# A change to a kernel

A Trainium2 kernel in Tile. Each change is traced through the code before it is run; then its result is given, and at the end why.

## The inputs

From the reference program:

~~~python
D_MODEL = 1024
BATCH = 1
SEQ = 512
DEPTH = 2
DEC_BATCH = 8
DEC_SEQ = 1
PAST_LEN = 2048
PAGE_SIZE = 128
N_META = 16
N_A_LAYERS = DEPTH // 2
N_B_LAYERS = DEPTH - N_A_LAYERS
SSM_EXPAND = 2
D_INNER = SSM_EXPAND * D_MODEL
SSM_HEAD_DIM = 64
SSM_HEADS = D_INNER // SSM_HEAD_DIM
SSM_GROUPS = 4
SSM_HEADS_PER_GROUP = SSM_HEADS // SSM_GROUPS
SSM_STATE = 128
D_CONV = 4
CONV_DIM = D_INNER + 2 * SSM_GROUPS * SSM_STATE
IN_PROJ_DIM = 2 * D_INNER + 2 * SSM_GROUPS * SSM_STATE + SSM_HEADS
SSD_CHUNK = 128
DIFF_HEADS = 8
DIFF_QK_DIM = 64
DIFF_V_DIM = 2 * DIFF_QK_DIM
ROT_DIM = DIFF_QK_DIM // 4
ROPE_THETA = 500000.0
Q_BLOCK = 128
D_FF = ((8 * D_MODEL + 3 * 256 - 1) // (3 * 256)) * 256
DEEPNORM_ALPHA = (2 * DEPTH) ** 0.25
DEEPNORM_BETA = (8 * DEPTH) ** -0.25
NORM_EPS = 1e-5
kernel_name = "yoco_mamba2_diffattn_decoder_step"
~~~

The reference program's inputs, by name, type and shape:

~~~text
x_prompt: float32 [1, 512, 1024]
x_sample: float32 [8, 1, 1024]
cache_k: float32 [160, 128, 8, 2, 64]
cache_v: float32 [160, 128, 8, 128]
state_ssm: float32 [1, 8, 32, 64, 128]
state_conv: float32 [1, 8, 3, 3072]
page_table: int32 [8, 16]
meta_tokens: float32 [16, 1024]
a_w_in: float32 [1, 1024, 5152]
a_conv_w: float32 [1, 4, 3072]
a_conv_b: float32 [1, 3072]
a_dt_bias: float32 [1, 32]
a_A_log: float32 [1, 32]
a_D: float32 [1, 32]
a_norm_w: float32 [1, 2048]
a_w_out: float32 [1, 2048, 1024]
kv_w_k: float32 [1024, 1024]
kv_w_v: float32 [1024, 1024]
b_w_q: float32 [1, 1024, 1024]
b_lambda: float32 [1, 4, 64]
b_subln_w: float32 [1, 128]
b_w_o: float32 [1, 1024, 1024]
ffn_w_gate: float32 [2, 1024, 2816]
ffn_w_up: float32 [2, 1024, 2816]
ffn_w_down: float32 [2, 2816, 1024]
ln_mix_w: float32 [2, 1024]
ln_mix_b: float32 [2, 1024]
ln_ffn_w: float32 [2, 1024]
ln_ffn_b: float32 [2, 1024]
~~~

## The kernel

This version passes the check below. Parts that the changes do not touch are left out, as marked.

~~~python
import heapq
import math
from contextlib import ExitStack
import numpy as np
import concourse.bass as bass
import concourse.tile as tile
from concourse import mybir
F32 = mybir.dt.float32
F32R = mybir.dt.float32r
BF16 = mybir.dt.bfloat16
I32 = mybir.dt.int32
AF = mybir.ActivationFunctionType
# ... lines 13 to 16 left out
P = 128
T = 536
NPR = 528
# ... lines 20 to 37 left out
def bc(ap, axis, n):
    a = [list(x) for x in ap.ap]
    a.insert(axis, [0, n])
    return bass.AP(tensor=ap.tensor, offset=ap.offset, ap=a)
# ... lines 42 to 81 left out
        self.busy = False
class Kernel:
    def __init__(self, tc, ins, outs):
        self.tc, self.nc = tc, tc.nc
        self.i, self.o = ins, outs
        self.S = Sched()
        self.S.tc = tc
    def mmr(self, out, l, r, start, stop):
        self.S.t += max(r.free_size(), 256) / 2400.0
        return self.nc.tensor.matmul(out, lhsT=l, rhs=r, start=start, stop=stop)
    def mmf(self, out, l, r, start=True, stop=True, share=1):
        self.S.t += max(4 * r.free_size() / 2400.0, 0.21) / share
        return self.nc.tensor.matmul(out, lhsT=l, rhs=r, start=start, stop=stop)
    def tr(self, out, in_, n):
        self.S.t += 0.11
        return self.nc.tensor.transpose(out, in_, self.ident[:n, :n])
    def ps(self, tag):
        return self.pp.tile([P, 512], F32, tag=tag, name="ps_" + tag)
    def gps(self):
        t = self.ps("g%d" % (self.gi % self.gn))
        self.gi += 1
        return t
    def wplan(self):
        i = self.i
        q = []
        def add(name, m, k0, k1):
            q.append((name, m, k0, k1))
        add("w_dt", 0, 0, 8)
        for m in XBC + list(range(16)):
            add("w_in", m, 0, 8)
        def groups(*gs):
            for g in gs:
                for name, m, parts in g:
                    for k0, k1 in parts:
                        add(name, m, k0, k1)
        groups(*[[("w_out", m, ((8, 16), (0, 8)))] for m in range(8)])
        for l in range(2):
            if l == 1:
                for h in range(8):
                    for w in ("w_k", "w_v", "w_q"):
                        add(w, h, 0, 8)
                for m in range(8):
                    add("w_o", m, 0, 6)
                for m in (0, 4):
                    add("w_o", m, 6, 8)
            for part in range(2):
                for j in range(11):
                    add("w_gate%d" % l, part * 11 + j, 0, 8)
                    add("w_up%d" % l, part * 11 + j, 0, 8)
                for m in range(8):
                    add("w_down%d" % l, m, part * 11, part * 11 + 6)
                    add("w_down%d" % l, m, part * 11 + 6, part * 11 + 11)
        self.wq = q
        self.wload = 0
        self.wsplit = 0
        self.wnext = 0
        self.wt = {}
    def wensure(self, load, split):
        nc = self.nc
        while self.wload < min(load, len(self.wq)):
            name, m, k0, k1 = self.wq[self.wload]
            n = k1 - k0
            mw = 32 if name == "w_dt" else P
            raw = self.wpool.tile([P, 8, P], F32, tag="raw", name="raw", bufs=3)
            if n == 2:
                n = 8
                src = self.i[name][m:m + 4][:, :, k0:k1, :].rearrange("m p k c -> p m (k c)")
                nc.scalar.dma_start(out=raw.rearrange("p (m k) c -> p m (k c)", k=2), in_=src)
            else:
                nc.scalar.dma_start(out=raw[:, :n, :mw], in_=self.i[name][m][:, k0:k1, :])
            self.wt[self.wload] = (raw, n, mw)
            self.wload += 1
        while self.wsplit < min(split, len(self.wq)):
            raw, n, mw = self.wt[self.wsplit]
            hi = self.wpool.tile([P, 8, P], F32R, tag="whi", name="whi", bufs=4)
            lo = self.wpool.tile([P, 8, P], F32R, tag="wlo", name="wlo", bufs=4)
            r = raw[:, :n, :mw]
            nc.scalar.copy(hi[:, :n, :mw], r)
            eng = self.lo_engine()
            eng.tensor_tensor(out=lo[:, :n, :mw], in0=r, in1=hi[:, :n, :mw].bitcast(F32), op=ALU.subtract)
# ... lines 162 to 168 stand in the diff
        i = self.wnext
        self.wnext += n
        self.wensure(i + n, i + n)
        out = [self.wt.pop(i + j) for j in range(n)]
        return out
    def wahead(self, n):
        self.wensure(self.wnext + max(n, 3), self.wnext + n)
    def unit(self, ps, chunks, xk, cols, m=P):
        c0, n = cols
        k = 0
        tot = sum(c[2] for c in chunks)
        for hi, lo, kc, mw in chunks:
            for j in range(kc):
                xh, xl = xk(k)
                xh, xl = xh[:, c0:c0 + n], xl[:, c0:c0 + n]
                self.mmr(ps[:m, :n], hi[:, j, :mw], xh, k == 0, False)
                self.mmr(ps[:m, :n], hi[:, j, :mw], xl, False, False)
                self.mmr(ps[:m, :n], lo[:, j, :mw], xh, False, k == tot - 1)
                k += 1
                if j % 2 == 1:
                    self.S.pump()
        self.S.pump()
    def split(self, hi, lo, x):
        self.nc.scalar.copy(hi, x)
        self.nc.vector.tensor_tensor(out=lo, in0=x, in1=hi.bitcast(F32), op=ALU.subtract)
    def ln_shift(self, m, tv, c0, n):
        V, A = self.nc.vector, self.nc.scalar
        kv = self.stat[0][:, c0:c0 + n]
        if m == 0:
            pk = self.ps(self.lnps[0])
            self.mmf(pk[:, :n], self.ones, tv)
            A.activation(kv, pk[:, :n], AF.Copy, scale=1.0 / P)
        V.tensor_tensor(out=tv, in0=tv, in1=kv, op=ALU.subtract)
    def ln_sum(self, m, tv, c0, n, fast):
        V, A, G = self.nc.vector, self.nc.scalar, self.nc.gpsimd
        sv, qv = (x[:, c0:c0 + n] for x in self.stat[1:])
        E = V if fast else G
        if m == 0:
            A.activation(qv, tv, AF.Square)
            G.tensor_scalar(out=sv, in0=tv, scalar1=1.0, scalar2=0.0, op0=ALU.mult, op1=ALU.add)
        else:
            sq = self.sp.tile([P, 268], F32, tag="sg", name="ln_sq", bufs=2)
            A.activation(sq[:, :n], tv, AF.Square)
            (V if fast == 2 else G).tensor_tensor(out=sv, in0=sv, in1=tv, op=ALU.add)
            E.tensor_tensor(out=qv, in0=qv, in1=sq[:, :n], op=ALU.add)
    def ln(self, t3, s2, q2, li, n, hilo=None, xf_out=None, after=None):
        nc = self.nc
        V, A, G = nc.vector, nc.scalar, nc.gpsimd
        yield 0.9
        pm, pv = (self.ps("c"), self.ps("d")) if n == 8 else (self.ps(self.lnps[0]), self.ps(self.lnps[1]))
        self.mmf(pm[:, :n], self.ones, s2)
        self.mmf(pv[:, :n], self.ones, q2)
        md = self.sp.tile([P, LNW], F32, tag="ln_md", name="ln_md")[:, :n]
        rs = self.sp.tile([P, LNW], F32, tag="ln_rs", name="ln_rs")[:, :n]
        mdi = A.activation(md, pm[:, :n], AF.Copy, scale=1.0 / 1024)
        A.activation(rs, pm[:, :n], AF.Square, scale=1.0 / 1024)
        V.scalar_tensor_tensor(out=rs, in0=pv[:, :n], scalar=1.0 / 1024, in1=rs, op0=ALU.mult, op1=ALU.subtract)
        V.tensor_scalar(out=rs, in0=rs, scalar1=0.0, scalar2=None, op0=ALU.max)
        self.rsqrt(rs, rs, 1.0, mdi)
        for k in range(8):
            if k % 2 == 0:
                t2 = t3[:, k:k + 2, :]
                (G if k >= 4 and n > 8 and not self.tight(li) else V).tensor_tensor(
                    out=t2, in0=t2, in1=bc(md, 1, 2), op=ALU.subtract)
                V.tensor_tensor(out=t2, in0=t2, in1=bc(rs, 1, 2), op=ALU.mult)
            w, b = self.lnw[:, li, k:k + 1], self.lnb[:, li, k:k + 1]
            if hilo is not None:
                hi, lo = hilo(k)
                A.activation(hi, t3[:, k, :], AF.Identity, bias=b, scale=w)
            if xf_out is not None:
                xf = xf_out(k)
            else:
                xf = self.sp.tile([P, LNW], F32, tag="lx", name="ln_xf", bufs=2)[:, :n]
            if (hilo is None and k % 2 == 0) or (self.tight(li) and k in KACT):
                A.activation(xf, t3[:, k, :], AF.Identity, bias=b, scale=w)
            else:
                E1 = V if self.tight(li) else G
                E1.tensor_scalar(out=xf, in0=t3[:, k, :], scalar1=w, scalar2=b, op0=ALU.mult, op1=ALU.add)
            if hilo is not None:
                (V if k % 2 == 0 or self.tight(li) else G).tensor_tensor(out=lo, in0=xf, in1=hi.bitcast(F32), op=ALU.subtract)
# ... lines 249 to 254 left out
    def rsqrt(self, out, in_, scale, after=None):
        A = self.nc.scalar
        p = out.partition_size()
        l = A.activation(out, in_, AF.Ln, bias=self.eps[:p, :], scale=scale)
        e = A.activation(out, out, AF.Exp, scale=-0.5)
# ... lines 260 to 268 left out
    def build(self):
        nc, tc = self.nc, self.tc
        with ExitStack() as ctx:
            self.cp = ctx.enter_context(tc.tile_pool(name="const", bufs=1))
            self.wpool = ctx.enter_context(tc.tile_pool(name="wts", bufs=1))
            self.rp = ctx.enter_context(tc.tile_pool(name="regions", bufs=1))
            self.dp = ctx.enter_context(tc.tile_pool(name="scratch", bufs=1, space=DRAM))
            self.pp = ctx.enter_context(tc.tile_pool(name="psum", bufs=1, space=PSUM))
            self.gi, self.gn = 0, 3
            self.lnps = "ab"
            self.lastexp = None
            self.phase = "mixer"
            self.wplan()
            self.consts()
            with tc.tile_pool(name="mixer", bufs=1, side="right") as mp:
                self.mp = mp
                self.mixer()
            with tc.tile_pool(name="rest", bufs=1, side="right") as sp:
                self.sp = sp
                self.rest()
    def region(self, tag, shape, dt, name):
        if tag == "dA":
            return self.sp.tile(shape, dt, tag=tag, name=name)
        return self.rp.tile(shape, dt, tag=tag, name=name)
    def consts(self):
        nc, i = self.nc, self.i
        cp = self.cp
        def load(name, shape, dt=F32):
            t = cp.tile(shape, dt, name="c_" + name, tag="c_" + name)
            self.later.append((t, i[name]))
            return t
        self.later = []
        self.ident = load("ident", [P, P])
        self.ones = cp.tile([P, P], F32, name="ones", tag="ones")
        nc.gpsimd.memset(self.ones, 1.0)
        self.eps = cp.tile([P, 1], F32, name="eps", tag="eps")
        nc.gpsimd.memset(self.eps, EPS)
        self.lnw = load("ln_w", [P, 4, 8])
        self.lnb = load("ln_b", [P, 4, 8])
        self.pt = cp.tile([1, P], I32, name="pt", tag="pt")
        self.later.append((self.pt, i["page_table"]))
    def mixer(self):
        nc, S, i, mp = self.nc, self.S, self.i, self.mp
        V, A, G = nc.vector, nc.scalar, nc.gpsimd
        xf = self.region("R2", [P, 8, T], F32, "xf")
        self.wensure(1, 0)
        for k in range(0, 8, 2):
            (nc.sync if k % 4 == 0 else nc.scalar).dma_start(out=xf[:, k:k + 2, :], in_=i["xT"][:, k:k + 2, :])
        self.xhi = self.region("R0", [P, 8, T], F32R, "xhi")
        self.xlo = self.region("R1", [P, 8, T], F32R, "xlo")
        self.wensure(3, 1)
        for k in range(8):
            self.split(self.xhi[:, k, :], self.xlo[:, k, :], xf[:, k, :])
        for t_, s_ in self.later:
            nc.sync.dma_start(out=t_, in_=s_)
        def load(name, shape):
            t = mp.tile(shape, F32, name="m_" + name, tag="m_" + name)
            nc.sync.dma_start(out=t, in_=i[name])
            return t
        self.cw = load("conv_w", [P, 24, 4])
        self.cb = load("conv_b", [P, 24])
        cst = mp.tile([P, 24, 3, 8], F32, name="cst", tag="raw", bufs=2)
        nc.sync.dma_start(out=cst, in_=i["state_conv"])
        self.tri = load("tri_le", [P, P])
        self.trig = load("tri_gt", [P, P])
        self.nw = load("norm_w", [P, 16])
        self.rmask = load("rowmask", [P, 2])
        self.Dc = mp.tile([P, 16], F32, name="Dc", tag="Dc")
        d = i["D"]
        for h2 in range(2):
            nc.sync.dma_start(out=self.Dc[64 * h2:64 * h2 + 64, :],
                                in_=bass.AP(tensor=d.tensor, offset=d.offset + h2, ap=[[0, 64], [2, 16]]))
        dtb = mp.tile([P, 32], F32, name="dtb", tag="dtb")
        alb = mp.tile([P, 32], F32, name="alb", tag="alb")
        for t, nm in ((dtb, "dt_bias"), (alb, "A_log")):
            s = i[nm]
            nc.sync.dma_start(out=t, in_=bass.AP(tensor=s.tensor, offset=s.offset, ap=[[0, P], [1, 32]]))
        self.cpre = mp.tile([P, 24, 8], F32, name="cpre", tag="cpre")
        tmp = mp.tile([P, 24, 8], F32, name="ctmp", tag="ctmp")
        V.tensor_tensor(out=self.cpre, in0=cst[:, :, 0, :], in1=bc(self.cw[:, :, 0], 2, 8), op=ALU.mult)
# ... lines 349 to 356 stand in the diff
        self.dtT = mp.tile([32, T], F32, name="dtT", tag="t1", bufs=1)
        self.wahead(2)
        for c0, n in HM:
            ps = self.gps()
            self.unit(ps, ch, xk, (c0, n), m=32)
            A.copy(self.dtT[:, c0:c0 + n], ps[:32, :n])
        self.Bx = self.region("R4a", [P, 4, T], F32, "Bx")
        self.Cx = self.region("R4b", [P, 4, T], F32, "Cx")
        self.xs = [self.region("R2", [P, 8, T], F32, "xs0"), self.region("R3", [P, 8, T], F32, "xs1")]
        self.szE = self.region("R6", [P, 8, T], F32, "szE")
        self.sq = self.cp.tile([P, T], F32, name="sumsq", tag="sumsq")
        self.szs = mp.tile([P, 16, 8], F32, name="szs", tag="szs")
        dtg = S.spawn(self.dt_stage(dtb, alb), 1.5)
        ssd, dec = [], []
        for m in XBC:
            ch = self.wget(1)
            self.wahead(2)
# ... lines 374 to 384 stand in the diff
                prev = ssd[-1] if ssd else None
                ssd.append(self.ssd_group(ci // 4, prev))
                S.spawn(ssd[-1], 5.0)
                dec.append(self.dec_ssm(ci // 4, dec[-1] if dec else None))
                S.spawn(dec[-1], 7.0)
        yhi, ylo = {}, {}
        def part(k):
            hi, lo, j = yhi[k // 4 if k >= 8 else 0], ylo[k // 8], k % 4 if k >= 8 else k
            return hi[:, j, :], lo[:, k % 8, :]
        def split_y(k):
            y = self.xs[k // 8][:, k % 8, :]
            hi, lo = part(k)
            w = self.nw[:, k:k + 1]
            A.activation(hi, y, AF.Copy, scale=w)
            V.scalar_tensor_tensor(out=lo, in0=y, scalar=w, in1=hi.bitcast(F32), op0=ALU.mult, op1=ALU.subtract)
        for m in range(16):
            if m == MSP:
                S.finish(ssd[3])
                S.finish(dec[3])
                yhi[2] = self.region("R4a", [P, 4, T], F32R, "yhi1")
                yhi[3] = self.region("R4b", [P, 4, T], F32R, "yhi2")
                ylo[1] = self.region("R5", [P, 8, T], F32R, "ylo1")
                v = self.xs[1][:, 0:4, NPR:]
                V.tensor_tensor(out=v, in0=v, in1=self.szs[:, 8:12, :], op=ALU.mult)
                for k in range(8, 12):
                    split_y(k)
            if m >= 4 and m % 4 == 0:
                S.finish(ssd[m // 4 - 1])
                for k in range(m - 4, m):
                    self.gate(k)
            ch = self.wget(1)
            self.wahead(2)
            for c0, n in HM:
                ps = self.gps()
                self.unit(ps, ch, xk, (c0, n))
                A.activation(self.szE[:, m % 4, c0:c0 + n], ps[:, :n], AF.Silu)
            if m < 12:
                G.tensor_scalar(out=self.szs[:, m, :], in0=self.szE[:, m % 4, NPR:], scalar1=1.0, scalar2=0.0,
                                op0=ALU.mult, op1=ALU.add)
        for k in range(12, 16):
            self.gate(k, T)
            split_y(k)
        st = mp.tile([P, 16, 8], F32, name="ssq", tag="ctmp")
        v = self.xs[0][:, :, NPR:]
        V.tensor_tensor(out=v, in0=v, in1=self.szs[:, 0:8, :], op=ALU.mult)
        yhi[0] = self.region("R0", [P, 8, T], F32R, "yhi0")
        ylo[0] = self.region("R1", [P, 8, T], F32R, "ylo0")
        for k in range(8):
            split_y(k)
        for r in range(2):
# ... lines 435 to 442 stand in the diff
            ps = self.ps("a")
            self.mmf(ps[:, :n], self.ones, self.sq[:, c0:c0 + n])
            self.rsqrt(self.rrms[:, c0:c0 + n], ps[:, :n], 1.0 / 2048)
# ... lines 446 to 459 stand in the diff
        V, A, G = self.nc.vector, self.nc.scalar, self.nc.gpsimd
        y = self.xs[k // 8][:, k % 8, :n]
        V.tensor_tensor(out=y, in0=y, in1=self.szE[:, k % 4, :n], op=ALU.mult)
        y = y[:, :NPR]
        if k == 0:
            A.activation(self.sq[:, :NPR], y, AF.Square)
# ... lines 466 to 472 stand in the diff
        pt = self.ps("a")
        self.tr(pt[:16, 0:32], self.dtT[:, 0:16], 32)
        for c in range(1, 5):
            self.tr(pt[:, 32 * c:32 * c + 32], self.dtT[:, CH[c][0]:CH[c][0] + P], 32)
        self.tr(pt[:8, 160:192], self.dtT[:, NPR:T], 32)
        small = lambda nm: mp.tile([P, 6, 32], F32, name=nm, tag="dt_" + nm)
        x, dt, a = small("x"), small("dt"), small("a")
        V.memset(x, 0.0)
        for c, p in ((0, 16), (5, 8)):
            V.tensor_tensor(out=x[:p, c, :], in0=pt[:p, 32 * c:32 * c + 32], in1=dtb[:p, :], op=ALU.add)
        V.tensor_tensor(out=x[:, 1:5, :], in0=pt[:, 32:160].rearrange("p (c h) -> p c h", h=32), in1=bc(dtb, 1, 4),
                        op=ALU.add)
        A.activation(alb, alb, AF.Exp)
        e, u, r = small("e"), small("u"), small("r")
        V.scalar_tensor_tensor(out=e, in0=x, scalar=-1.0, in1=x, op0=ALU.mult, op1=ALU.min)
        A.activation(e, e, AF.Exp)
        V.tensor_scalar(out=u, in0=e, scalar1=1.0, scalar2=None, op0=ALU.add)
        A.activation(dt, u, AF.Ln)
        V.tensor_scalar(out=r, in0=u, scalar1=-1.0, scalar2=None, op0=ALU.add)
        V.tensor_tensor(out=e, in0=e, in1=r, op=ALU.subtract)
        V.reciprocal(r, u)
        V.tensor_tensor(out=e, in0=e, in1=r, op=ALU.mult)
        V.tensor_tensor(out=dt, in0=dt, in1=e, op=ALU.add)
        V.scalar_tensor_tensor(out=dt, in0=x, scalar=0.0, in1=dt, op0=ALU.max, op1=ALU.add)
        V.scalar_tensor_tensor(out=a, in0=dt, scalar=-1.0, in1=bc(alb, 1, 6), op0=ALU.mult, op1=ALU.mult)
        self.dt, self.a = dt, a
        yield 8.0
        self.acs, self.dec = mp.tile([P, 5, 32], F32, name="acs", tag="dt_x"), mp.tile([P, 5, 32], F32, name="dec", tag="dt_e")
        ar = a[:, 1:5, :].rearrange("p c h -> p (c h)")
        pb = self.ps("b")
        for s, m in ((0, self.tri), (256, self.trig)):
# ... lines 504 to 513 stand in the diff
        for c in range(4):
            self.mmf(pc[:32, P * c:P * c + P], a[:, c + 1, :], self.tri)
        V.tensor_copy(acsT[:, :16], pd[:32, :16])
        V.tensor_copy(acsT[:, 16:], pc[:32, :])
        self.scr_acs = self.dp.tile([32, NPR], F32, name="scr_acs", tag="scr_acs")
        nc.sync.dma_start(out=self.scr_acs, in_=acsT)
        yield 0.1
    def ssd_group(self, g, prev):
        nc, mp = self.nc, self.mp
        V, A, G = nc.vector, nc.scalar, nc.gpsimd
        while prev is not None and id(prev) not in self.S.done:
            yield 1.0
        xs = lambda i: self.xs[g // 2][:, 4 * (g % 2) + i, :]
        B, C = self.Bx[:, g, :], self.Cx[:, g, :]
        sc = self.scr_acs
        ab = self.region("R5", [P, 8, NPR], F32, "acsb")
        nc.sync.dma_start(out=ab, in_=bass.AP(tensor=sc.tensor, offset=sc.offset + 8 * g * NPR,
                                              ap=[[0, P], [NPR, 8], [1, NPR]]))
        E = self.szE[:, 4:8, :NPR]
        for h2 in range(2):
            nc.sync.dma_start(out=E[64 * h2:64 * h2 + 64], in_=bass.AP(
                tensor=sc.tensor, offset=sc.offset + (8 * g + h2) * NPR, ap=[[0, 64], [2 * NPR, 4], [1, NPR]]))
        yield 7.0
        A.activation(E, E, AF.Exp)
        tot = mp.tile([P, 8, 5], F32, tag="tot", name="tot", bufs=2)
        A.activation(tot, ab[:, :, 15:NPR:128], AF.Exp)
        Sp = None
        v8 = lambda ap: ap.rearrange("p (h d) -> p h d", d=64)
        for c, (c0, n) in enumerate(CH):
            hs = slice(8 * g, 8 * g + 8)
            pa, pb = self.ps("a"), self.ps("b")
            for i in range(4):
                self.tr(pa[:n, P * i:P * i + P], xs(i)[:, c0:c0 + n], P)
            self.tr(pb[:n, P:2 * P], B[:, c0:c0 + n], P)
            self.mmf(pb[:n, :n], B[:, c0:c0 + n], C[:, c0:c0 + n])
            Xdt = mp.tile([P, 512], F32, tag="Xdt", name="Xdt", bufs=1)
            Xde = mp.tile([P, 512], F32, tag="Xde", name="Xde", bufs=1)
            Bt = mp.tile([P, P], F32, tag="Bt", name="Bt", bufs=1)
# ... lines 552 to 569 stand in the diff
                self.mmf(yd[64 * (h % 2):64 * (h % 2) + 64, h // 2, :n], Xdt[:n, 64 * h:64 * h + 64], L[:n, h, :])
            if c > 0:
# ... lines 572 to 586 stand in the diff
                V.tensor_tensor(out=Sn, in0=Sn, in1=pst, op=ALU.add)
            else:
# ... lines 589 to 594 stand in the diff
        V, A, G = nc.vector, nc.scalar, nc.gpsimd
        if g == 0:
            self.scr_rows = self.dp.tile([8, 2080], F32, name="scr_rows", tag="scr_rows")
            dAr = mp.tile([8, 32], F32, name="dAr", tag="dt_u")
            A.activation(dAr, self.a[:8, 5, :], AF.Exp)
            nc.gpsimd.dma_start(out=self.scr_rows[:, 2048:], in_=dAr)
        scr = self.scr_rows
        while prev is not None and id(prev) not in self.S.done:
            yield 1.0
        xs = self.xs[g // 2][:, 4 * (g % 2):4 * (g % 2) + 4, NPR:]
        v8 = lambda ap: ap.rearrange("p (h d) -> p h d", d=64)
        pa = self.ps("e")
        for j in range(4):
            self.tr(pa[:8, P * j:P * j + P], xs[:, j, :], P)
        rows = mp.tile([8, 512], F32, name="rows", tag="dx", bufs=2)
        V.tensor_tensor(out=v8(rows), in0=v8(pa[:8, :]), in1=bc(self.dt[:8, 5, 8 * g:8 * g + 8], 2, 64), op=ALU.mult)
        nc.gpsimd.dma_start(out=scr[:, 512 * g:512 * g + 512], in_=rows)
        if g == 0:
            self.dA = mp.tile([P, 8, 32], F32, name="dA", tag="dA")
            nc.gpsimd.dma_start(out=self.dA, in_=bass.AP(tensor=scr.tensor, offset=scr.offset + 2048,
                                                         ap=[[0, P], [2080, 8], [1, 32]]))
        ysum = mp.tile([P, 512], F32, name="ysum", tag="ysum")
        yield 4.0
        for bq in range(2):
            sts = []
            for j in range(4):
                b = 4 * bq + j
                st = mp.tile([P, 512], F32, tag="st", name="st", bufs=5)
                dx = mp.tile([P, 512], F32, tag="dx", name="dx", bufs=2)
# ... lines 624 to 630 stand in the diff
                sts.append(st)
                yield 2.5
            pe = self.ps("e")
            for j in range(4):
                self.mmf(pe[32 * j:32 * j + 32, :], self.Cx[:, g, T - 32:T], sts[j], share=4)
            mk = self.rmask[:, bq:bq + 1]
            if bq == 0:
                V.tensor_scalar(out=ysum, in0=pe, scalar1=mk, scalar2=None, op0=ALU.mult)
            else:
                V.scalar_tensor_tensor(out=ysum, in0=pe, scalar=mk, in1=ysum, op0=ALU.mult, op1=ALU.add)
        yield 1.5
        pa = self.ps("e")
        for j in range(4):
            self.tr(pa[:, P * j:P * j + P], ysum[:, P * j:P * j + P], P)
        tmp = mp.tile([P, 4, 8], F32, name="ytmp", tag="ytmp")
        V.tensor_tensor(out=tmp, in0=xs, in1=bc(self.Dc[:, 4 * g:4 * g + 4], 2, 8), op=ALU.mult)
        yv = bass.AP(tensor=pa.tensor, offset=pa.offset + 24, ap=[list(pa.ap[0]), [P, 4], [4, 2], [33, 4]])
        V.tensor_tensor(out=xs.rearrange("p i (q j) -> p i q j", j=4), in0=tmp.rearrange("p i (q j) -> p i q j", j=4),
                        in1=yv, op=ALU.add)
        yield 0.5
    def rest(self):
        nc, S, i, sp = self.nc, self.S, self.i, self.sp
        V, A, G = nc.vector, nc.scalar, nc.gpsimd
        self.stat = [sp.tile([P, T], F32, name="st" + x, tag="st" + x) for x in "ksq"]
        t = self.region("R6", [P, 8, T], F32, "t0")
        nc.sync.dma_start(out=t, in_=i["xT"])
        x1h = self.region("R2", [P, 8, T], F32R, "x1hi")
        x1l = self.region("R3", [P, 8, T], F32R, "x1lo")
        self.xs1 = sp.tile([P, 8, 32], F32, name="xs1", tag="xs1")
        G.memset(self.xs1, 0.0)
        def evac_out(m, ps, c0, n):
            tv = t[:, m, c0:c0 + n]
            u = sp.tile([P, 268], F32, tag="sg", name="u", bufs=2)[:, :n]
            V.tensor_tensor(out=u, in0=ps[:, :n], in1=self.rrms[:, c0:c0 + n], op=ALU.mult)
            V.scalar_tensor_tensor(out=tv, in0=tv, scalar=ALPHA, in1=u, op0=ALU.mult, op1=ALU.add)
            self.ln_shift(m, tv, c0, n)
            self.ln_sum(m, tv, c0, n, 2 * (m == 7))
        def ln0(hf, c0, n):
            after = None if hf == 0 else lambda k, xf: V.tensor_copy(self.xs1[:, k, :8], xf[:, NPR - c0:NPR - c0 + 8])
            return self.lnp(t, 0, c0, n, hilo=lambda k: (x1h[:, k, c0:c0 + n], x1l[:, k, c0:c0 + n]), after=after)
        gens = self.proj([[(m, 2)] for m in range(6)] + [[(6, 2), (7, 2)]], self.yk, HM, evac_out, ln0)
        self.phase = "ffn"
        self.early_get = self.early_loads()
        x1k = lambda k: (x1h[:, k, :], x1l[:, k, :])
        x2 = {}
        def start_early():
            self.early_gen = S.spawn(self.early(), 0.0)
        def mk_x2():
            x2["h"] = self.region("R0", [P, 8, T], F32R, "x2hi")
            x2["l"] = self.region("R1", [P, 8, T], F32R, "x2lo")
        def lnf0(hf, c0, n):
            if hf == 0:
                mk_x2()
            return self.lnp(t2[0], 1, c0, n, hilo=lambda k: (x2["h"][:, k, c0:c0 + n], x2["l"][:, k, c0:c0 + n]))
        t2 = [None]
        def mk_t0():
            t2[0] = self.region("R6", [P, 8, T], F32, "t1")
            return t2[0]
        gens = self.ffn(x1k, HF, mk_t0, lnf0, gens, after_first=start_early)
        S.finish(self.early_gen)
        self.attention(x2, gens)
        x3 = [self.region("R2", [P, 8, T], F32R, "x3hi"), self.region("R6", [P, 8, T], F32R, "x3lo")]
        gens = self.out_norm(x2, x3)
        x3k = lambda k: (x3[0][:, k, :], x3[1][:, k, :])
        t4 = [None]
        def mk_t4():
            t4[0] = self.region("R0", [P, 8, T], F32, "t4")
            return t4[0]
        def lny(hf, c0, n):
            yf = self.region("R3" if hf == 0 else "R1", [P, 8, n], F32, "yf%d" % hf)
            def after(k, xf):
                if k % 2 == 1:
                    nc.sync.dma_start(out=self.o["y"][:, k - 1:k + 1, c0 - 16:c0 - 16 + n], in_=yf[:, k - 1:k + 1, :])
            return self.lnp(t4[0], 3, c0, n, xf_out=lambda k: yf[:, k, :], after=after)
        gens = self.ffn(x3k, HL, mk_t4, lny, gens, regs=("R5", "dA"))
        for g in gens:
            S.finish(g)
    def resid(self, tv, xh, xl, ps):
        V = self.nc.vector
        V.scalar_tensor_tensor(out=tv, in0=xh.bitcast(F32), scalar=ALPHA, in1=ps, op0=ALU.mult, op1=ALU.add)
        V.scalar_tensor_tensor(out=tv, in0=xl.bitcast(F32), scalar=ALPHA, in1=tv, op0=ALU.mult, op1=ALU.add)
# ... lines 712 to 729 left out
        V, A = nc.vector, nc.scalar
# ... lines 731 to 781 left out
    def early_loads(self):
        nc, i, sp = self.nc, self.i, self.sp
        self.r5 = self.region("R5", [P, 4, 1024], F32, "r5")
        self.dd = sp.tile([P, 4, 1024], F32, name="dd", tag="dA")
# ... lines 786 to 793 left out
        st = {"load": 0, "use": 0}
        def load(upto):
            while st["load"] < min(upto, len(plan)):
                w, m, nm, k = plan[st["load"]]
                nc.sync.dma_start(out=slots[st["load"] % 4][:, :nm, :],
                                  in_=i[w][m:m + nm][:, :, k:k + 2, :].rearrange("m p k c -> p m (k c)"))
                st["load"] += 1
        def get():
            load(st["use"] + 3)
            d = slots[st["use"] % 4]
            st["use"] += 1
# ... lines 805 to 807 left out
        return st, get
    def early(self):
        nc, S, i, sp = self.nc, self.S, self.i, self.sp
        V, A, G = nc.vector, nc.scalar, nc.gpsimd
        st, get = self.early_get
        def block8(nm, nk, xk, pace=3.2, after=None):
# ... lines 814 to 825 left out
            A.copy(r[:16 * nm, :256], ps[:16 * nm, :256])
            st["row"] = r
        def tblock(nm):
            ps = self.ps("b")
            n = 16 * nm
            for u in range(2):
                self.tr(ps[:, P * u:P * u + n], st["row"][:n, P * u:P * u + P], n)
# ... lines 833 to 855 left out
        sq = sp.tile([P, 8, 8], F32, name="esq", tag="d_ob", bufs=1)
        pk = self.ps("c")
        self.mmf(pk[:, :8], self.ones, ts[:, 0, :])
        A.activation(ss[:, 0, :], pk[:, :8], AF.Copy, scale=1.0 / P)
        V.tensor_tensor(out=ts, in0=ts, in1=bc(ss[:, 0, :], 1, 8), op=ALU.subtract)
        A.activation(sq, ts, AF.Square)
        V.reduce_sum(ss[:, 0, :], ts.rearrange("p k b -> p b k"), axis=AX)
        V.reduce_sum(ss[:, 1, :], sq.rearrange("p k b -> p b k"), axis=AX)
# ... lines 864 to 875 left out
        V.tensor_copy(qr, st["row"][:, :256])
# ... lines 877 to 879 left out
        cs, sn = bc(rot[:, 0, :], 1, 4), bc(rot[:, 1, :], 1, 4)
        V.tensor_tensor(out=tm[:, 0], in0=x1v, in1=cs, op=ALU.mult)
        V.tensor_tensor(out=tm[:, 1], in0=x2v, in1=sn, op=ALU.mult)
        V.tensor_tensor(out=tm[:, 2], in0=x2v, in1=cs, op=ALU.mult)
        V.tensor_tensor(out=tm[:, 3], in0=x1v, in1=sn, op=ALU.mult)
        V.tensor_tensor(out=x1v, in0=tm[:, 0], in1=tm[:, 1], op=ALU.subtract)
        V.tensor_tensor(out=x2v, in0=tm[:, 2], in1=tm[:, 3], op=ALU.add)
# ... lines 887 to 897 left out
    def decode(self):
        nc, S, i, sp = self.nc, self.S, self.i, self.sp
        V, A, G = nc.vector, nc.scalar, nc.gpsimd
# ... lines 901 to 917 left out
        for n in range(N + VL + 1):
# ... lines 919 to 930 left out
            if n < N:
                kt = kslot[n % 3]
                G.tensor_tensor(out=kt, in0=kt, in1=qslot[b % 2], op=ALU.mult)
# ... lines 934 to 948 left out
    def dec_softmax(self, b, sc):
        nc, sp = self.nc, self.sp
        V, A = nc.vector, nc.scalar
# ... lines 952 to 960 left out
        V.tensor_scalar(out=dg, in0=self.ident[:16, :16], scalar1=m1, scalar2=None, op0=ALU.mult)
# ... lines 962 to 965 left out
        V.tensor_tensor(out=s3, in0=s3, in1=bc(self.Mb[:, b, :], 1, 16), op=ALU.subtract)
        A.activation(sc[:, :256], sc[:, :256], AF.Exp, scale=0.125)
# ... lines 968 to 971 left out
    def dec_out(self, b, pe):
        sp = self.sp
        V, A = self.nc.vector, self.nc.scalar
        ob = sp.tile([P, 256], F32, tag="d_ob", name="d_ob", bufs=1)
        A.copy(ob, pe[:, :256])
# ... lines 977 to 982 left out
    def attention(self, x2, gens):
        nc, S, i, sp = self.nc, self.S, self.i, self.sp
        V, A, G = nc.vector, nc.scalar, nc.gpsimd
        self.gn = 2
        self.gi = 0
        self.phase = "attn"
# ... lines 989 to 1014 left out
        V.tensor_tensor(out=lv[:, 0:4:2, :], in0=lv[:, 0:4:2, :], in1=lv[:, 1:4:2, :], op=ALU.mult)
        V.reduce_sum(l2, lv[:, 0:4:2, :], axis=AX)
        A.activation(l2, l2, AF.Exp)
        self.nlam = sp.tile([P, 1], F32, name="nlam", tag="nlam")
        V.tensor_tensor(out=self.nlam, in0=l2[:, 1:2], in1=l2[:, 0:1], op=ALU.subtract)
        V.tensor_scalar(out=self.nlam, in0=self.nlam, scalar1=-LAM0, scalar2=None, op0=ALU.add)
        self.subw = sp.tile([P, 1], F32, name="subw", tag="subw")
        nc.sync.dma_start(out=self.subw, in_=i["subln_w"])
        V.tensor_scalar(out=self.subw, in0=self.subw, scalar1=1.0 - LAM0, scalar2=None, op0=ALU.mult)
# ... lines 1024 to 1026 left out
        A.copy(kz.rearrange("p s a b c -> p (s a b c)"), nz)
# ... lines 1028 to 1037 left out
        def kvq(h, wi, ch, hf):
# ... lines 1039 to 1041 left out
            A.copy((self.kf, self.vf, self.qf)[wi][h % 2][:, c0:c0 + n], ps[:, :n])
        for h in range(8):
            if h == 0:
                chs = [self.wget(1) for _ in range(3)]
                for hf in range(2):
                    S.finish(gens[hf])
                    if hf == 1:
                        for k in range(8):
                            A.copy(x2["h"][:, k, NPR:], self.xs2[:, k, :8])
                            V.tensor_tensor(out=x2["l"][:, k, NPR:], in0=self.xs2[:, k, :8],
                                            in1=x2["h"][:, k, NPR:].bitcast(F32), op=ALU.subtract)
# ... lines 1053 to 1065 left out
    def out_norm(self, x2, x3):
        nc, S = self.nc, self.S
        V, A = nc.vector, nc.scalar
# ... lines 1069 to 1071 left out
        self.olo = self.region("dA", [P, 8, T], F32R, "olo")
# ... lines 1073 to 1091 left out
        self.phase = "ffn"
# ... lines 1093 to 1096 left out
        for hf, (c0, n) in enumerate(HL):
# ... lines 1098 to 1110 left out
        V = self.nc.vector
        for c0, n in halves:
# ... lines 1113 to 1122 left out
    def head(self, h):
        nc, S, i, sp = self.nc, self.S, self.i, self.sp
        V, A, G = nc.vector, nc.scalar, nc.gpsimd
# ... lines 1126 to 1135 left out
        for d, s in ((self.qsm, qf), (self.ksm, kf), (self.vsm, vf)):
            G.tensor_scalar(out=d[:, h, :], in0=s[:, NPR:], scalar1=1.0, scalar2=0.0, op0=ALU.mult, op1=ALU.add)
        kz = self.kz[s2]
        for c in range(2):
            r = slice(64 * c, 64 * c + 64)
            A.copy(kz[r, :, c, :], khl[r, :, 512:NPR].bitcast(F32))
# ... lines 1142 to 1146 left out
        A.copy(vtok, pd)
        A.copy(vmeta[:16, :], pc[:16, :P])
# ... lines 1149 to 1155 left out
        def maps(b):
# ... lines 1157 to 1183 left out
            for c in range(2):
                A.activation(pw[:, c, :n1], pt[c][:, :n1], AF.Exp, bias=m[:, c:c + 1], scale=0.125,
                             accum_out=sm[:, c:c + 1])
                if px is not None:
                    A.activation(pw[:, c, 512:nk], pxv[:, c, :], AF.Exp, bias=m[:, c:c + 1], scale=0.125,
# ... lines 1189 to 1198 left out
        def values(b):
# ... lines 1200 to 1207 left out
            A.copy(wt[:, :nk - 16], pd[:, :nk - 16])
            A.copy(wtm[:16, :], pm[:16, :])
# ... lines 1210 to 1214 left out
            A.copy(ob[:, P * b:P * b + P], ov)
# ... lines 1216 to 1231 left out
        V.tensor_tensor(out=ss, in0=ss, in1=s0, op=ALU.add)
        A.activation(rs, ss, AF.Ln, scale=1.0 / 128)
        A.activation(rs, rs, AF.Exp, scale=-0.5)
        o3 = ob[:, 0:512].rearrange("p (b d) -> p b d", d=P)
        V.tensor_tensor(out=o3, in0=o3, in1=bc(rs, 2, P), op=ALU.mult)
# ... lines 1237 to 1240 left out
        if h < 6:
            A.activation(self.oF[:, h, 16:NPR], pd, AF.Copy, scale=self.subw)
# ... lines 1243 to 1247 left out
    def split_w(self, hi, lo, x):
        self.nc.scalar.activation(hi, x, AF.Copy, scale=self.subw)
        self.nc.vector.scalar_tensor_tensor(out=lo, in0=x, scalar=self.subw, in1=hi.bitcast(F32), op0=ALU.mult,
                                            op1=ALU.subtract)
    def dec_final(self):
        nc, sp = self.nc, self.sp
        V, A = nc.vector, nc.scalar
# ... lines 1255 to 1260 left out
        V.tensor_tensor(out=prv, in0=self.qsm, in1=self.ksm, op=ALU.mult)
# ... lines 1262 to 1268 left out
        V.tensor_tensor(out=m2, in0=self.Mb, in1=sn, op=ALU.max)
        V.tensor_tensor(out=eM, in0=self.Mb, in1=m2, op=ALU.subtract)
        V.tensor_tensor(out=eN, in0=sn, in1=m2, op=ALU.subtract)
        A.activation(eM, eM, AF.Exp, scale=0.125)
        A.activation(eN, eN, AF.Exp, scale=0.125)
        V.tensor_tensor(out=self.Sb, in0=self.Sb, in1=eM, op=ALU.mult)
        V.tensor_tensor(out=self.Sb, in0=self.Sb, in1=eN, op=ALU.add)
        V.reciprocal(self.Sb, self.Sb)
        V.tensor_tensor(out=self.oT, in0=self.oT, in1=eM, op=ALU.mult)
# ... lines 1278 to 1280 left out
        V.tensor_tensor(out=self.oT, in0=self.oT, in1=eN, op=ALU.add)
        V.tensor_tensor(out=self.oT, in0=self.oT, in1=self.Sb, op=ALU.mult)
        o = pr[:, :, 0:8]
        V.scalar_tensor_tensor(out=o, in0=bh(self.oT)[:, :, :, 1], scalar=self.nlam, in1=bh(self.oT)[:, :, :, 0],
                               op0=ALU.mult, op1=ALU.add)
        sq = m2[:, :, 0:8]
        V.tensor_tensor(out=sq, in0=o, in1=o, op=ALU.mult)
        yield 0.5
        pc = self.ps("c")
        self.mmf(pc[:, 0:64], self.ones, sq)
        rs = eM[:, :, 0:8]
        self.rsqrt(rs, pc[:, 0:64].rearrange("p (b h) -> p b h", h=8), 1.0 / 128)
        V.tensor_tensor(out=o, in0=o, in1=rs, op=ALU.mult)
# ... lines 1294 to 1356 left out
OUTS = {"y": (P, 8, 520), "k": (8, P, T), "v": (8, P, T), "ssm_p": (P, 2048), "conv_p": (P, 24, 3),
        "ssm_s": (8, P, 2048), "conv_s": (P, 24, 3, 8)}
# ... lines 1359 to 1366 left out
def unpack(r):
# ... lines 1368 to 1371 left out
    cs = g["conv_s"].transpose(3, 2, 1, 0).reshape(8, 3, 3072)
    cp = g["conv_p"].transpose(2, 1, 0).reshape(3, 3072)
# ... lines 1374 to 1386 left out
~~~

## The check

Each version is built for the chip and then run in the instruction-level simulator with its race detector on. The run must end, and the outputs must be finite and agree with the reference within bounds. A version can fail by a data race, a semaphore race, a deadlock, NaN or inf, wrong values, a read of memory that it has not written, or a refusal by the build. The simulator fills memory that was never written with NaN and refuses most reads of bytes that still belong to an earlier tile. Tile gives a tile its slot at its first write; tiles of one tag take their slots in the order in which the code first writes them, while other ready work may be reordered; a deadlock over slots is found when the kernel is built. The race detector takes semaphore waits and drains, with what follows from them, as order. Queue order serves between TensorE's matmuls and transposes, except in the row-tile case below; on another engine it does not order a compute instruction's write after an earlier compute instruction's read, whatever the distance. It also counts as data races, when nothing orders them, two engines on one PSUM bank and 32-partition quadrant, reads included; two matmuls from different row tiles of one tiling mode into one bank and quadrant; and two Pool instructions in which different Q7 cores both read or both write the same 16 partitions, the cores being counted from each operand's start partition. A wait on an engine's compute instruction covers its earlier compute instructions. Most reads of SBUF or PSUM bytes last written under another tensor's name are refused, padding included.

## Change 1, to the kernel above

~~~diff
--- before.py
+++ after.py
@@ -162,7 +162,7 @@
             self.wt[self.wsplit] = (hi, lo, n, mw)
             self.wsplit += 1
     def lo_engine(self):
-        if self.phase in ("mixer", "attn") and self.wsplit > 3:
+        if self.phase == "attn":
             return self.nc.gpsimd
         return self.nc.vector
     def wget(self, n):
@@ -349,8 +349,7 @@
         for k in (1, 2):
             V.tensor_tensor(out=tmp, in0=cst[:, :, k, :], in1=bc(self.cw[:, :, k], 2, 8), op=ALU.mult)
             V.tensor_tensor(out=self.cpre, in0=self.cpre, in1=tmp, op=ALU.add)
-        self.cvp = mp.tile([P, 24, 3], F32, name="cvp", tag="cvp")
-        self.cvs = mp.tile([P, 24, 8], F32, name="cvs", tag="ctmp")
+        self.cv = mp.tile([P, 24, 11], F32, name="cv", tag="cv")
         nc.sync.dma_start(out=self.o["conv_s"][:, :, 0:2, :], in_=i["state_conv"][:, :, 1:3, :])
         xk = lambda k: (self.xhi[:, k, :], self.xlo[:, k, :])
         ch = self.wget(1)
@@ -374,11 +373,14 @@
             ci = m - 16
             raw = mp.tile([P, T + 3], F32, tag="raw", name="raw", bufs=2)
             G.memset(raw[:, 0:3], 0.0)
+            dst = (self.Bx if ci < 20 else self.Cx)[:, ci % 4, :] if ci >= 16 else self.xs[ci // 8][:, ci % 8, :]
             for c0, n in HM:
                 ps = self.gps()
                 self.unit(ps, ch, xk, (c0, n))
                 A.copy(raw[:, 3 + c0:3 + c0 + n], ps[:, :n])
-            dst = (self.Bx if ci < 20 else self.Cx)[:, ci % 4, :] if ci >= 16 else self.xs[ci // 8][:, ci % 8, :]
+                A.activation(dst[:, c0:c0 + n], ps[:, :n], AF.Identity, bias=self.cb[:, ci:ci + 1],
+                             scale=self.cw[:, ci, 3:4])
+            A.copy(self.cv[:, ci, :], ps[:, 257:268])
             S.spawn(self.conv(ci, raw, dst), 0.3)
             if ci < 16 and ci % 4 == 3:
                 S.finish(dtg)
@@ -435,8 +437,8 @@
             v = self.xs[r][:, :, NPR:]
             V.tensor_tensor(out=st[:, 8 * r:8 * r + 8, :], in0=v, in1=v, op=ALU.mult)
         V.reduce_sum(self.sq[:, NPR:], st.rearrange("p a b -> p b a"), axis=AX)
-        nc.sync.dma_start(out=self.o["conv_p"], in_=self.cvp)
-        nc.sync.dma_start(out=self.o["conv_s"][:, :, 2, :], in_=self.cvs)
+        nc.sync.dma_start(out=self.o["conv_p"], in_=self.cv[:, :, 0:3])
+        nc.sync.dma_start(out=self.o["conv_s"][:, :, 2, :], in_=self.cv[:, :, 3:])
         self.yk = lambda k: part((k + 8) % 16)
         self.rrms = self.sq
         for c0, n in HM:
@@ -446,14 +448,10 @@
     def conv(self, ci, raw, dst):
         V, A, G = self.nc.vector, self.nc.scalar, self.nc.gpsimd
         w = self.cw
-        V.tensor_scalar(out=dst, in0=raw[:, 3:], scalar1=w[:, ci, 3:4], scalar2=self.cb[:, ci:ci + 1],
-                        op0=ALU.mult, op1=ALU.add)
         for k in (2, 1, 0):
             V.scalar_tensor_tensor(out=dst[:, :NPR], in0=raw[:, k:k + NPR], scalar=w[:, ci, k:k + 1],
                                    in1=dst[:, :NPR], op0=ALU.mult, op1=ALU.add)
         V.tensor_tensor(out=dst[:, NPR:], in0=dst[:, NPR:], in1=self.cpre[:, ci, :], op=ALU.add)
-        for o, s in ((self.cvp[:, ci, :], raw[:, NPR:NPR + 3]), (self.cvs[:, ci, :], raw[:, 3 + NPR:])):
-            G.tensor_scalar(out=o, in0=s, scalar1=1.0, scalar2=0.0, op0=ALU.mult, op1=ALU.add)
         yield 4.0
         A.activation(dst, dst, AF.Silu)
     def gate(self, k, n=NPR):
@@ -466,7 +464,7 @@
         else:
             t = self.mp.tile([P, NPR], F32, tag="t1", name="gsq", bufs=1)
             A.activation(t, y, AF.Square)
-            G.tensor_tensor(out=self.sq[:, :NPR], in0=self.sq[:, :NPR], in1=t, op=ALU.add)
+            V.tensor_tensor(out=self.sq[:, :NPR], in0=self.sq[:, :NPR], in1=t, op=ALU.add)
     def dt_stage(self, dtb, alb):
         nc, mp = self.nc, self.mp
         V, A = nc.vector, nc.scalar
@@ -504,10 +502,12 @@
             self.mmf(pb[:, s + 32:s + 160], m, ar)
             self.mmf(pb[:16, s:s + 32], m[:16, :16], a[:16, 0, :])
         v3 = lambda ap: ap.rearrange("p (c h) -> p c h", h=32)
-        V.tensor_copy(self.acs[:, 1:5, :], v3(pb[:, 32:160]))
-        V.tensor_copy(self.acs[:16, 0, :], pb[:16, 0:32])
+        A.activation(self.acs[:, 1:5, :], v3(pb[:, 32:160]), AF.Copy, scale=-1.0)
+        A.activation(self.acs[:16, 0, :], pb[:16, 0:32], AF.Copy, scale=-1.0)
         A.activation(self.dec[:, 1:5, :], v3(pb[:, 288:416]), AF.Exp)
         A.activation(self.dec[:16, 0, :], pb[:16, 256:288], AF.Exp)
+        V.tensor_tensor(out=self.dec[:, 1:5, :], in0=self.dec[:, 1:5, :], in1=self.dt[:, 1:5, :], op=ALU.mult)
+        V.tensor_tensor(out=self.dec[:16, 0, :], in0=self.dec[:16, 0, :], in1=self.dt[:16, 0, :], op=ALU.mult)
         acsT = mp.tile([32, NPR], F32, name="acsT", tag="t1", bufs=1)
         pc, pd = self.ps("c"), self.ps("d")
         self.mmf(pd[:32, :16], a[:16, 0, :], self.tri[:16, :16])
@@ -552,18 +552,17 @@
             CBm = mp.tile([P, P], F32, tag="CBm", name="CBm", bufs=1)
             L = ab[:, :, c0:c0 + n]
             for h in range(8):
-                V.tensor_scalar(out=L[:n, h, :], in0=ab[:n, h, c0:c0 + n], scalar1=self.acs[:n, c, 8 * g + h:8 * g + h + 1],
-                                scalar2=0.0, op0=ALU.subtract, op1=ALU.min)
+                A.activation(L[:n, h, :], ab[:n, h, c0:c0 + n], AF.Exp, bias=self.acs[:n, c, 8 * g + h:8 * g + h + 1])
+            A.copy(Bt[:n, :], pb[:n, P:2 * P])
             V.tensor_tensor(out=v8(Xdt[:n, :]), in0=v8(pa[:n, :]), in1=bc(self.dt[:n, c, hs], 2, 64), op=ALU.mult)
-            G.tensor_tensor(out=v8(Xde[:n, :]), in0=v8(Xdt[:n, :]), in1=bc(self.dec[:n, c, hs], 2, 64), op=ALU.mult)
-            A.copy(Bt[:n, :], pb[:n, P:2 * P])
             V.tensor_tensor(out=CBm[:n, :n], in0=pb[:n, :n], in1=self.tri[:n, :n], op=ALU.mult)
-            A.activation(L[:n, :, :], L[:n, :, :], AF.Exp)
+            V.tensor_tensor(out=v8(Xde[:n, :]), in0=v8(pa[:n, :]), in1=bc(self.dec[:n, c, hs], 2, 64), op=ALU.mult)
             yield 2.0
-            V.tensor_tensor(out=L[:n, :, :], in0=L[:n, :, :], in1=bc(CBm[:n, :n], 1, 8), op=ALU.mult)
+            V.scalar_tensor_tensor(out=L[:n, :, :], in0=L[:n, :, :], scalar=1.0, in1=bc(CBm[:n, :n], 1, 8),
+                                   op0=ALU.min, op1=ALU.mult)
             Sn = mp.tile([P, 512], F32, tag="S", name="S", bufs=2)
             if c > 0:
-                G.tensor_tensor(out=v8(Sn), in0=v8(Sp), in1=bc(tot[:, :, c], 2, 64), op=ALU.mult)
+                V.tensor_tensor(out=v8(Sn), in0=v8(Sp), in1=bc(tot[:, :, c], 2, 64), op=ALU.mult)
             yield 2.0
             yd = self.ps("c").rearrange("p (i l) -> p i l", l=P)
             for h in range(8):
@@ -572,15 +571,11 @@
                 yo = self.ps("d").rearrange("p (i l) -> p i l", l=P)
                 for i in range(4):
                     self.mmf(yo[:, i, :n], Sp[:, P * i:P * i + P], C[:, c0:c0 + n])
-                t1 = mp.tile([P, 4, P], F32, tag="t1", name="t1", bufs=1)
-                V.tensor_tensor(out=t1, in0=yo, in1=E[:, :, c0:c0 + n], op=ALU.mult)
-                V.tensor_tensor(out=t1, in0=t1, in1=yd, op=ALU.add)
+                y = E[:, :, c0:c0 + n]
+                V.tensor_tensor(out=y, in0=yo, in1=y, op=ALU.mult)
+                V.tensor_tensor(out=y, in0=y, in1=yd, op=ALU.add)
             else:
-                t1 = yd[:, :, :n]
-            for i in range(4):
-                x = xs(i)[:, c0:c0 + n]
-                V.scalar_tensor_tensor(out=x, in0=x, scalar=self.Dc[:, 4 * g + i:4 * g + i + 1], in1=t1[:, i, :],
-                                       op0=ALU.mult, op1=ALU.add)
+                A.copy(E[:, :, :n], yd[:, :, :n])
             pst = self.ps("d")
             self.mmf(pst, Bt[:n, :], Xde[:n, :])
             if c > 0:
@@ -589,6 +584,10 @@
                 V.tensor_copy(Sn, pst)
             Sp = Sn
             yield 1.0
+        for i in range(4):
+            x = xs(i)[:, :NPR]
+            V.scalar_tensor_tensor(out=x, in0=x, scalar=self.Dc[:, 4 * g + i:4 * g + i + 1], in1=E[:, i, :],
+                                   op0=ALU.mult, op1=ALU.add)
         nc.sync.dma_start(out=self.o["ssm_p"][:, 512 * g:512 * g + 512], in_=Sp)
     def dec_ssm(self, g, prev):
         nc, mp, i = self.nc, self.mp, self.i
@@ -624,7 +623,7 @@
                 nc.sync.dma_start(out=st, in_=i["state_ssm"][b][:, 512 * g:512 * g + 512])
                 nc.sync.dma_start(out=dx, in_=bass.AP(tensor=scr.tensor, offset=scr.offset + b * 2080 + 512 * g,
                                                       ap=[[0, P], [1, 512]]))
-                G.tensor_tensor(out=v8(st), in0=v8(st), in1=bc(self.dA[:, b, 8 * g:8 * g + 8], 2, 64), op=ALU.mult)
+                V.tensor_tensor(out=v8(st), in0=v8(st), in1=bc(self.dA[:, b, 8 * g:8 * g + 8], 2, 64), op=ALU.mult)
                 V.scalar_tensor_tensor(out=st, in0=dx, scalar=self.Bx[:, g, NPR + b:NPR + b + 1], in1=st,
                                        op0=ALU.mult, op1=ALU.add)
                 nc.gpsimd.dma_start(out=self.o["ssm_s"][b][:, 512 * g:512 * g + 512], in_=st)
~~~

### Trace

1. The diff, hunk by hunk.
- `lo_engine`: in the mixer phase the `wlo` subtraction moves from Pool to VectorE.
- `cvp` and `cvs` (tags `cvp`, `ctmp`) become `cv` [P,24,11], tag `cv`.
- XBC loop: ScalarE writes `dst` from PSUM with the fourth tap and bias, and copies `ps[:, 257:268]` to `cv`.
- The output DMAs read slices of `cv`.
- `conv`: loses its first tap and the Pool copies.
- `gate`: the `sq` sum moves to VectorE.
- `dt_stage`: `acs` is stored negated by ScalarE; `dec` is multiplied by `dt`.
- `ssd_group`: Exp takes the bias `-acs`; the clamp follows Exp; `Xde` comes from PSUM `pa`; the `Sn` product moves to VectorE.
- `ssd_group`: `E` becomes the y accumulator; tile `t1` goes; the D term is added once at the end.
- `dec_ssm`: the `st` product moves to VectorE.

2. `lo_engine`. The operands are `r` (F32), `hi.bitcast(F32)` and `lo` (F32R), all in SBUF. The same call already ran on VectorE in the ffn phase and for the first three splits. `wsplit > 3` only kept the earliest splits off Pool, and by the attention phase `wsplit` is far above 3.

3. `cv` indices. The halves in `HM` are defined on a left-out line. The scratch tiles of 268 columns and `T = 536` agree with (0,268) and (268,268). Then columns 257..267 of the last `ps` are tokens 525..535: three prompt tokens (525..527) and eight decode tokens (528..535). The old code read `raw[:, 528:531]`, which with the offset of 3 is tokens 525..527, and `raw[:, 531:]`, tokens 528..535. They match. `XBC` is also on a left-out line; the old `cvp` needed all 24 `ci` values as well, so `cv` is filled wherever it was. Both DMA shapes, [P,24,3] and [P,24,8], fit their targets, and `conv_s` slots 0:2 and 2 are disjoint.

4. Does `cv` still fit? In bytes per partition:
- `wts`: 11 × 4096 = 45056.
- Regions R0, R1, R2, R3, R5, R6: 6 × 17152; R4a and R4b: 2 × 8576. Together 120064.
- Constants: 512+512+32+128+128+512+2144 = 3968.
- Mixer before: loads cw 384, cb 96, tri and trig 1024, nw 64, rmask 32, Dc 64, dtb and alb 256 = 1920; `raw` 4608; cpre and ctmp 1536; cvp 288; t1 2144; szs 512; six `dt_` tags 4608; tot 320; Xdt and Xde 4096; Bt and CBm 1024; S 4096; dA 1024; dx 4096; st 10240; ysum 2048; ytmp 128. Sum 42688.

The total is 211776. The Trainium skill's SBUF page gives about 208 KiB usable, 212992. The change takes off 288 and adds 1056, giving 212544, which leaves only a few hundred bytes. `t1` stays at 2144 because `dtT` [32,536] sets it. Tags in left-out lines could alter the sum; on the printed lines it fits.

5. `dst` written early. For `ci < 8` it is `xs0` in R2, after `xf`, whose readers are the eight `split` calls emitted long before. First-write order remains xf then xs0. ScalarE's Identity takes per-partition `scale` and `bias`, as `ln` does. Both halves write all 536 columns before `S.spawn(self.conv(...))`. `conv` then adds taps 2, 1, 0 from `raw`, adds `cpre` to the decode columns, and applies Silu. The formula is unchanged. Three reads of the `g` bank are all on ScalarE, and Tile holds the next matmul until they end.

6. Slot tags in the mixer. `ctmp` is now tmp, then ssq; the middle tile is gone and no later first write precedes an earlier one. `t1` runs dtT, acsT, gsq. The removed `t1` tile sat between them and leaves no wait behind.

7. Sign of `acs`. Its only printed reader is the Exp bias. `acsT` comes from separate matmuls and stays positive in sense, so L = exp(ab − acs), as before. For c = 0, `acs[:16, 0, :]` and `dec[:16, 0, :]` are written and n = 16, so rows 16 and up are never read. `dec` and `acs` take tags `dt_e` and `dt_x`, whose old tiles' last uses come before; `dt` has its own tag. The new multiply reads `self.dt` rows written by the full-tile ops.

8. `Xde`. Old: (x·dt)·dec. New: x·(dec·dt). VectorE takes one PSUM input (`pa`) and one broadcast SBUF input, within the PSUM page's limit. ScalarE's `Bt` copy and VectorE's `CBm` both read bank `pb`; Tile serialises two engines on one bank.

9. Clamp order. Where l < s the exponent is positive, up to the decay summed over 127 tokens, so Exp may overflow to inf. Does it spread? `op0=ALU.min` with 1.0 turns inf into 1, and `op1=ALU.mult` by `CBm`, which `tri` has zeroed there, gives 0. No inf·0 is formed. On the kept side the exponent is at most about zero, so min changes only rounding. Whether an intermediate inf itself trips the run depends on decay magnitudes and on what is checked; the stated check asks for finite outputs, and the input distributions are not printed. This stays an open risk. `tot` reads `ab` before L overwrites it, both on ScalarE with Tile's tracking.

10. `E` as accumulator. Chunk 0: E[:, :, 0:16] is overwritten by `yd`; its exp value is not needed, since c = 0 has no `yo`. Chunk 1: columns 16..143 become yo·E, then plus `yd`; each op has one PSUM input. Chunk 4 covers 400..527. All 528 columns hold y before the final `x*D + E[:, i, :]`. Chunk transposes read `xs` unmodified, and the final op comes after them all. The next group's DMA into E waits on `S.done` in emission and on Tile's WAR edge. Gate Silu uses `szE[:, 0:4]`, disjoint from 4:8. Decode columns 528.. of `xs` are untouched.

11. Engine moves in `gate`, `Sn` and `st`: all SBUF operands starting at partition 0, same formulas. Fewer Pool instructions remain, so no new Pool pair arises.

12. Weighing. Indices, slots, signs and PSUM operands all close. The riskiest new access is Exp without a prior clamp, closed numerically by `op0=ALU.min, op1=ALU.mult`; an inf trapped mid-run is the main way to fail, with the small space margin second. The forecast is a pass, with that reservation.

Verdict before the run: it passes the check (chance of passing: 64 in 100).

### Result

The version produced NaN or inf.

~~~text
NonfiniteError: dt.float32@acsb_741_set+1600:[[4224, 128], [1, 128]]_acted has 179 nonfinite elements, 1.092529296875%
~~~

## Trying a fix

Step 9 left this open. In `acsb`, offset 1600 is 3·528+16: head 3, chunk 1, under `L`; 179 of 128·128 Exp outputs are nonfinite, before `op0=ALU.min` runs. The exponent must be bounded before Exp; bounding `ab` by `acs` keeps the bias form.

~~~diff
--- before.py
+++ after.py
@@ -552,6 +552,8 @@
             CBm = mp.tile([P, P], F32, tag="CBm", name="CBm", bufs=1)
             L = ab[:, :, c0:c0 + n]
+            V.scalar_tensor_tensor(out=L[:n, :, :], in0=L[:n, :, :], scalar=-1.0, in1=bc(self.acs[:n, c, hs], 2, n),
+                                   op0=ALU.mult, op1=ALU.max)
             for h in range(8):
-                A.activation(L[:n, h, :], ab[:n, h, c0:c0 + n], AF.Exp, bias=self.acs[:n, c, 8 * g + h:8 * g + h + 1])
+                A.activation(L[:n, h, :], L[:n, h, :], AF.Exp, bias=self.acs[:n, c, 8 * g + h:8 * g + h + 1], scale=-1.0)
             A.copy(Bt[:n, :], pb[:n, P:2 * P])
             V.tensor_tensor(out=v8(Xdt[:n, :]), in0=v8(pa[:n, :]), in1=bc(self.dt[:n, c, hs], 2, 64), op=ALU.mult)
~~~

With N the stored negated sum, VectorE leaves max(-ab, N), and Exp takes N - max(-ab, N), which is never above zero; on the kept side it is ab + N as before. No tile is added. The new instruction overwrites `ab`, which ScalarE read for `tot`, so it needs a wait that Tile supplies. The remaining risk is a second fault later in the group that the stop at chunk 1 hid; a pass is likely. Chance of passing: 84 in 100.

The patched version passed the check.

The run confirms that the Exps into `L` give no nonfinite value any more and that no second fault that this check reports hid behind the first; the patched version was not run on a chip. The patch cures the fault, since the exponent is bounded before Exp. The per-head bias and the negated `acs` stay. It adds one VectorE instruction per chunk, on which the eight Exps wait, and `op0=ALU.min` now changes at most rounding.

## Why change 1 failed

The rule comes from the check and its message: a nonfinite intermediate is itself refused, not only a nonfinite output. Before the change, `op0=ALU.subtract, op1=ALU.min` against 0.0 bounded the exponent ahead of Exp, in the half that `tri` masks too. By the code's arithmetic min(inf, 1.0) is 1 and the zero of `CBm` removes it, so a chip would likely get right values; not run.

The trace in hindsight. Step 9 went wrong. It found the overflow and called it "an open risk", but leaned on "the stated check asks for finite outputs" and "No inf·0 is formed", so the inf was weighed mainly by whether it reaches an output. The check also lists "NaN or inf" among the failures, without limiting it to the outputs. Step 12 then ranked it as a reservation to a pass.

The printed evidence pointed the other way: the removed line clamped before Exp, and the new one clamped after. The size of the decay was left as unprinted, but across the 127 steps of a chunk a mean decay of only about 0.7 per token reaches 88.7, beyond which an fp32 exp overflows.

The space sum of step 4 recounts to 212544 against about 208 KiB. The patched version keeps `cv` and adds no tile, so the margin named there was no fault. Step 2 miscounted in passing: `self.wsplit` is raised only after the call, so `self.wsplit > 3` kept the first four splits (0 to 3) on VectorE, not three; nothing hangs on it.

To carry over. When a change moves a clamp from before an Exp to after it, make sure that the exponent stays below the overflow limit over the masked half as well, by its known range or by a bound ahead of Exp. A stored inf fails this check even if a later min and a zero mask would remove it.
